# A change to a kernel

A Trainium2 kernel in raw Bass. Each change is traced through the code before it is run; then its result is given, and at the end why.

## The inputs

From the reference program:

~~~python
D_MODEL = 2048
BATCH = 1
SEQ = 256
DEPTH = 2
DEC_BATCH = 8
DEC_SEQ = 8
PAST_LEN = 2048
PAGE_SIZE = 128
N_META = 16
N_EVEN = (DEPTH + 1) // 2
N_ODD = DEPTH // 2
D_A = D_MODEL // 2
H_A = 8
BS_A = D_A // H_A
CONV_A = 4
C_RG = 8.0
D_B = D_MODEL // 2
H_B = 8
DK_B = D_B // H_B
DV_B = D_B // H_B
CHUNK_B = 64
LB_FLOOR = 1e-30
D_C = D_MODEL // 2
GROUP_C = 16
G_C = D_C // GROUP_C
P_C = 64
D_FF = ((8 * D_MODEL // 3 + 127) // 128) * 128
CONV_F = 3
EPS = 1e-6
EVEN_SPLITS = (D_A, D_A, D_B, D_B, D_B, D_B)
EVEN_SPLIT_IDX = tuple(int(v) for v in np.cumsum(EVEN_SPLITS)[:-1])
kernel_name = "hybrid_rglru_hgrn2_s5_convffn_step"
F32 = jnp.float32
~~~

The reference program's inputs, by name, type and shape:

~~~text
x_prompt: float32 [1, 256, 2048]
x_sample: float32 [8, 8, 2048]
state_a_conv: float32 [1, 8, 3, 1024]
state_a_h: float32 [1, 8, 1024]
state_b_S: float32 [1, 8, 8, 128, 128]
state_c_re: float32 [1, 8, 64, 64]
state_c_im: float32 [1, 8, 64, 64]
state_ffn_conv: float32 [2, 8, 2, 5504]
meta_tokens: float32 [16, 2048]
g_mix: float32 [2, 2048]
w_in_e: float32 [1, 2048, 6144]
conv_a_w: float32 [1, 4, 1024]
conv_a_b: float32 [1, 1024]
w_ra: float32 [1, 8, 128, 128]
b_ra: float32 [1, 8, 128]
w_ia: float32 [1, 8, 128, 128]
b_ia: float32 [1, 8, 128]
lam_a: float32 [1, 1024]
lb_logits: float32 [1, 1024]
gn_b: float32 [1, 1024]
w_out_e: float32 [1, 2048, 2048]
w_in_c: float32 [1, 2048, 1024]
lam_re: float32 [1, 64, 64]
lam_im: float32 [1, 64, 64]
log_dt: float32 [1, 64]
bmat_re: float32 [1, 64, 64, 16]
bmat_im: float32 [1, 64, 64, 16]
cmat_re: float32 [1, 64, 16, 64]
cmat_im: float32 [1, 64, 16, 64]
d_skip: float32 [1, 1024]
w_glu_v: float32 [1, 1024, 2048]
w_glu_g: float32 [1, 1024, 2048]
g_ffn: float32 [2, 2048]
w_up: float32 [2, 2048, 5504]
w_gate: float32 [2, 2048, 5504]
conv_f_w: float32 [2, 3, 5504]
conv_f_b: float32 [2, 5504]
w_down: float32 [2, 5504, 2048]
g_final: float32 [2048]
~~~

## The kernel

This version passes the check below. Parts that the changes do not touch are left out, as marked.

~~~python
import numpy as np
import concourse.bass as bass
from concourse import mybir
from contextlib import ExitStack
F32 = mybir.dt.float32
F32R = mybir.dt.float32r
U32 = mybir.dt.uint32
ALU = mybir.AluOpType
ACT = mybir.ActivationFunctionType
ds = bass.ds
P = 128
D = 2048
DC = D // P
META, SEQ = 16, 256
TP = META + SEQ
NS, LS = 8, 8
T = TP + NS * LS
DA = D // 2
HEADS = DA // P
# ... lines 20 to 23 left out
RING = 4
TILE_K = 8
TW = TILE_K * P
PARTS = [(0, 15), (15, 14), (29, 14)]
G5, C5, P5 = 64, 16, 64
# ... lines 29 to 35 stand in the diff
PCH = TP // CH
LEVELS = (0, 1, 2, 4, 8, 16, 32, 64, 128, 256)
NLV = len(LEVELS)
LVR, LVT = 16, NLV + 1
LV_HALF = {5: 1, 6: 2, 7: 4, 8: 5, 9: 7, 10: 8}
LV_END = {4: 0, 6: 3, 8: 6, 10: 9}
DECAYS = {2: (0, 168), 4: (168, 84), 8: (252, 42), 16: (294, 17), 32: (311, 8), 64: (319, 4), 128: (323, 2)}
POOL_HEAD, DVE_HEAD = 9, 12
# ... lines 44 to 53 stand in the diff
                  ("conv_f_w", 258), ("conv_f_b", 86),
                  ("conv_a_w", 32), ("conv_a_b", 8), ("b_ra", 8), ("b_ia", 8), ("lam_a", 8), ("lb", 8),
                  ("gn_b", 8), ("d_skip", 8), ("a_h", 64), ("a_conv", 192)):
# ... lines 57 to 59 left out
class Steps:
    def __init__(self, eng, sem):
        self.eng, self.sem, self.base, self.k, self.i, self.per = eng, sem, 0, 0, None, 0
    def then(self, ins):
        ins.then_inc(self.sem, 1)
        self.k += 1
        if self.i is None:
            self.eng.wait_ge(self.sem, self.base + self.k)
        else:
            self.eng.wait_ge(self.sem, self.i * self.per + (self.base + self.k))
# ... lines 70 to 73 left out
    def need(self, k):
        if self.i is None:
            self.eng.wait_ge(self.sem, self.base + k)
        else:
            self.eng.wait_ge(self.sem, self.i * self.per + (self.base + k))
    def enter(self, i, per, first=0):
        self.base += self.k - first * per
        self.k, self.i, self.per = 0, i, per
    def leave(self, end):
        assert self.k == self.per, (self.k, self.per)
        self.base += end * self.per
        self.k, self.i = 0, None
class Phase:
# ... lines 87 to 93 left out
    def group(self, i, r):
        return i * self.groups + (self.group0 + r)
    def bank(self, r):
# ... lines 97 to 120 left out
STORES_A = len(conv_row_parts(216, 24)) + 2
STORES_F = len(conv_row_parts(774, 86))
STORES_C = 4
def build(nc, a, o):
    PH, _ = plan()
    ctx = ExitStack()
    with ctx:
        def sb(name, shape, dt=F32):
            return ctx.enter_context(nc.sbuf_tensor(name, shape, dt))
        def sem(name):
            return ctx.enter_context(nc.semaphore(name))
# ... lines 132 to 136 left out
        ident = sb("ident", [P, P])
# ... lines 138 to 140 left out
        ssq = sb("ssq", [P, T])
        sq = sb("sq", [P, T])
        hlast = sb("hlast", [P, 1 + NS, HEADS])
        ncva = sb("ncva", [P, 1 + NS, 3, HEADS])
        tiny = sb("tiny", [P, 12, HEADS])
# ... lines 146 to 148 left out
        def place(name, shape, at, dt=F32):
# ... lines 150 to 153 left out
        act, at_h = place("act", [P, 16, 2, T], 0, F32R)
        h, at_u = place("h", [P, DC, 2, T], at_h, F32R)
        def union(at, *items):
            out = []
            for name, shape in items:
                t, at = place(name, shape, at)
                out.append(t)
            return out
# ... lines 162 to 168 left out
        slot_bytes = 2 * T * 4
        sqj, tsq, tss, DG = union(0, ("sqj", [P, 3, 4, D // 4]), ("tsq", [P, 3, 4]), ("tss", [P, 4]), ("DG", [P, 3, P]))
        XC, RT = union(14 * slot_bytes, ("XC", [P, T]), ("RT", [P, T]))
        UPW = 2 + TP + NS * (2 + LS)
        UP, CV, GT, AC, SF, NCF, srow, orow = union(
            at_u, ("UP", [P, UPW]), ("CV", [P, UPW]), ("GT", [P, T]), ("AC", [P, T]),
            ("SF", [P, NS * 2, FFC]), ("NCF", [P, 1 + NS, 2, FFC]), ("srow", [P, 6, P]), ("orow", [P, 7, P]))
# ... lines 176 to 194 stand in the diff
        CTs5 = (CT1, CT2, CT3, CT4)
        GS, VT = union(at_u, ("GS", [P, T]), ("VT", [P, T]))
        yg, yo = union(at_u, ("yg", [P, 2, T]), ("yo", [P, 3, D]))
        wide = [ctx.enter_context(nc.psum_tensor(f"banks{4 * i}", [P, 4, 512], F32)) for i in range(2)]
        bank = [wide[i // 4][:, i % 4, :] for i in range(8)]
        BA = (bank[3], bank[4])
        BM = (bank[5], bank[6])
# ... lines 202 to 209 left out
        evac = sem("evac")
# ... lines 211 to 213 left out
        ms_done = sem("ms_done")
# ... lines 215 to 223 left out
        out_dma = sem("out_dma")
# ... lines 225 to 233 left out
        wr_in, ss_in, s_out = sem("wr_in"), sem("ss_in"), sem("s_out")
        up_in, cv0, cv2, gelu, prod = sem("up_in"), sem("cv0"), sem("cv2"), sem("gelu"), sem("prod")
        sf_in, sf_t, sf_c = sem("sf_in"), sem("sf_t"), sem("sf_c")
# ... lines 237 to 246 stand in the diff
        flat = lambda x: x.rearrange("(c p) -> c p", p=P)
        rowsets = [
            [(a["g_mix"].rearrange("l (c p) -> (l c) p", p=P), 32), (a["g_ffn"].rearrange("l (c p) -> (l c) p", p=P), 32),
             (flat(a["g_final"]), 16)],
# ... lines 251 to 258 left out
        def x_columns(eng, g):
            xp, xsm = a["x_prompt"][0], a["x_sample"].rearrange("s t d -> (s t) d")
            cols = slice(g * (D // 4), (g + 1) * (D // 4))
            for t, r0, r1, src in ((0, 0, META, a["meta_tokens"]), (0, META, P, xp[0:P - META]), (1, 0, P, xp[P - META:2 * P - META]),
                                   (2, 0, META, xp[2 * P - META:SEQ]), (2, META, META + NS * LS, xsm)):
                eng.dma_start(xin[r0:r1, t, cols], src[:, cols]).then_inc(x_in[g], 16)
# ... lines 265 to 276 left out
        def decays(h):
            if h == 1:
                return FM[:, 0:T]
            at, n = DECAYS[h]
# ... lines 281 to 285 left out
        EM_AT = {1: 0, 2: 168, 4: 252, 8: 294, 16: 311, 32: 319, 64: 323}
# ... lines 287 to 289 left out
        def by_block(t):
            prompt = t[:, 0:TP].rearrange("p (c i e) -> p e i c", i=CH // STEP, e=STEP)
            return prompt[:, :, 1:4, :], prompt[:, :, 0, :], t[:, TP:T].rearrange("p (s b e) -> p e b s", b=LS // STEP, e=STEP)
# ... lines 293 to 323 stand in the diff
            for g in (0, 2, 3):
                x_columns(e, g)
            def load(ph, i, j, w, k0, kn, c):
                e.wait_ge(split, ph.tile(i, j) + 1)
                e.dma_start(raw[:, j % RING, 0:kn * P].rearrange("p (k n) -> p k n", k=kn),
                            w[k0 * P:(k0 + kn) * P, ds(c, P)].rearrange("(k p) n -> p k n", p=P)) \
# ... lines 330 to 332 left out
            for j in range(12):
                load(ph, 0, j, a["w_in_e"][0], 8 * (j % 2), 8, columns[j // 2])
                if j == RING - 1:
                    e.dma_start(masks[:], a["c_masks"]).then_inc(rows_in, 16)
                    for q, sets in enumerate(rowsets):
                        r = 0
                        for src, n in sets if q else ():
                            e.dma_start(rows[r:r + n, q, :], src).then_inc(rows_in, 16)
# ... lines 341 to 367 left out
        def _(e):
# ... lines 369 to 478 left out
            first = PH["wout"]
# ... lines 480 to 491 left out
            def store_rows(src, parts, dst_p, dst_s):
                for q, r0, n, whose, to in parts:
                    dst = dst_p if whose == "p" else dst_s
# ... lines 495 to 575 left out
            def poles(b, j):
# ... lines 577 to 586 left out
                if (b, j) == (4, 0):
                    e.wait_ge(t5, 2)
                    for r in range(2):
                        for hb in range(2):
                            for g in range(2):
                                rowsl = slice(g * P5, (g + 1) * P5)
                                src = bank[3 + 2 * r + hb][rowsl].rearrange("p (q g c) -> p q g c", g=2, c=C5)[:, :, g, :]
                                sc.activation(C0[rowsl, r, 16 * hb:16 * hb + 16, :], src, ACT.Copy)
                    e.wait_ge(t5, 3)
                    sc.activation(st5.rearrange("p s r k -> p (s r k)"), bank[2], ACT.Copy).then_inc(c0_made, 1)
# ... lines 597 to 601 left out
            for i in range(4):
                for j in range(4):
# ... lines 604 to 606 left out
                    if (i, j) in BX_COPIED:
                        k = BX_COPIED.index((i, j))
                        for b in range(4):
                            r, hb = b // 2, b % 2
                            e.wait_ge(bt_t, 4 * k + b + 1)
                            sc.activation(BT[:, 4 * hb:4 * hb + 4, k, r, :], bank[2 + b].rearrange("p (j n) -> p j n", j=4),
                                          ACT.Copy).then_inc(bt_c, 1)
            e.wait_ge(bx_used, STEP)
            for g in range(2):
# ... lines 616 to 632 stand in the diff
                    e.wait_ge(act_lo, 16 + FFC + k - YS_RING + 1)
                ys = ys5[:, k % YS_RING]
                for to, x in zip(by_block(ys), blocked(bank[(4 + k) % 8][:, 0:STEP * XW])):
                    order = "p e i c -> p c i e" if len(to.shape) == 4 else "p e c -> p c e"
                    ins = sc.activation(to.rearrange(order), x.rearrange(order), ACT.Gelu_apprx_tanh)
# ... lines 638 to 650 stand in the diff
                    round_tile(ph, i, j)
                    if j % 2:
                        e.wait_ge(used, ph.tile(i, j) + 1 + CREDIT)
                        sc.activation(GS[:], bank[j][:, 0:T], ACT.Sigmoid).then_inc(gsig, 1)
# ... lines 655 to 665 stand in the diff
            for c in range(DC):
                e.wait_ge(y_t, c + 1)
                sc.activation(yo[:, 0:2, c * P:(c + 1) * P], bank[c % 2][:, 0:256].rearrange("p (a n) -> p a n", a=2), ACT.Copy)
                sc.activation(yo[0:64, 2, c * P:(c + 1) * P], bank[c % 2][0:64, 256:384], ACT.Copy).then_inc(y_c, 1)
                if c % 4 == 3:
                    c0, c1 = (c - 3) * P, (c + 1) * P
                    e.wait_ge(y_c, c + 1)
                    e.dma_start(o["y_prompt"][0, 0:P, c0:c1], yo[:, 0, c0:c1]).then_inc(out_dma, 16)
                    e.dma_start(o["y_prompt"][0, P:2 * P, c0:c1], yo[:, 1, c0:c1]).then_inc(out_dma, 16)
                    e.dma_start(o["y_sample"].rearrange("s t d -> (s t) d")[:, c0:c1], yo[0:64, 2, c0:c1]).then_inc(out_dma, 16)
            e.wait_ge(out_dma, 16 * (STORES_A + 2 * STORES_F + STORES_C + 12))
            e.wait_ge(s_out, 32 * HEADS + 16)
        @block.gpsimd
        def _(e):
            gp = nc.gpsimd
            st = Steps(e, pchain)
            def square(xc):
                st.then(gp.tensor_tensor(sq[:], xc, xc, ALU.mult))
                gp.tensor_tensor(ssq[:], ssq[:], sq[:], ALU.add).then_inc(ssq_added, 1)
            e.wait_ge(once, 1)
            e.wait_ge(rows_t, 9)
            with e.Fori(0, HEADS) as i:
                n = i + 1
                e.dma_start(WR[:, 0, :], a["w_ra"][0, ds(i, 1)].rearrange("a k n -> k (a n)")).then_inc(wr_in, 16)
                e.dma_start(WR[:, 1, :], a["w_ia"][0, ds(i, 1)].rearrange("a k n -> k (a n)")).then_inc(wr_in, 16)
# ... lines 691 to 695 left out
                e.wait_ge(evac, PH["head"].group(i, 1) + 1 + BANK_CREDIT)
                e.wait_ge(inter, i + 1)
                gp.tensor_tensor(QF[:], Q[:], FM[:], ALU.mult).then_inc(lv_ready, 1)
                for s in range(1, NLV - 1):
                    h, cols = LEVELS[s], level_cols(LEVELS[s])
                    e.wait_ge(lv_done, i * NLV + (s + 1))
                    by = lambda k: decays(h)[:, k:cols // h:2].unsqueeze(2).to_broadcast([P, cols // (2 * h), h])
# ... lines 703 to 708 left out
                    if s == 5:
# ... lines 710 to 712 left out
                        ends = st.mark(gp.tensor_tensor(FE[:], f, ones[:, 0:NS], ALU.mult))
# ... lines 714 to 719 left out
                gp.tensor_tensor(TVM[0:80], TV[0:80, 2:3, :].to_broadcast([80, NS, P]),
                                 M8[0:80].unsqueeze(2).to_broadcast([80, NS, P]), ALU.mult).then_inc(tvm, 1)
# ... lines 722 to 724 left out
                gp.tensor_tensor(IG[:, 1:T], IG[:, 1:T], RT[:, 1:T], ALU.mult).then_inc(b_ready, 1)
                st.leave(HEADS)
            def squares(ph, groups, norm):
                e.wait_ge(ms_done, norm)
                st.then(gp.memset(ssq[:], 0.0))
                with e.Fori(0, ph.bodies) as i:
                    st.enter(i, 2)
                    for r in range(2):
                        e.wait_ge(evac, ph.group(i, groups[r]) + 1 + BANK_CREDIT)
# ... lines 734 to 736 left out
            def load_past(l):
                src = a["state_ffn_conv"][l].rearrange("s r (c p) -> (s r c) p", p=P)
                for q in range(6):
                    w = min(P, 688 - q * P)
                    e.dma_start(srow[0:w, q, :], src[q * P:q * P + w]).then_inc(sf_in, 16)
# ... lines 742 to 745 left out
            e.wait_ge(ms_done, 2)
# ... lines 747 to 749 left out
            for r, n in enumerate(("bmat_re", "bmat_im")):
                e.dma_start(Bn[:, r], a[n][0].rearrange("(q g) p c -> (g p) q c", g=2)).then_inc(in5, 16)
            for r, n in enumerate(("cmat_re", "cmat_im")):
                e.dma_start(CN[:, r], a[n][0].rearrange("(j g) c p -> (g c) j p", g=8)).then_inc(in5, 16)
# ... lines 754 to 777 stand in the diff
            gp.memset(U5[:], 0.0).then_inc(u5_zero, 1)
            st.then(gp.memset(BX[:], 0.0))
            for g in range(2):
                rowsl = slice(g * P5, (g + 1) * P5)
                ins = gp.tensor_copy(diagonal(BX, g), B2[rowsl].rearrange("p r (j q) c -> p (r j) q c", q=4))
            ins.then_inc(bx_made, 1)
# ... lines 784 to 814 stand in the diff
        @block.vector
        def _(e):
# ... lines 817 to 824 left out
            def lo_of_x(c, g, hn):
                e.wait_ge(h_hi, hn)
                hi = part(h, c, 0).bitcast(F32)
                v.scalar_tensor_tensor(out=part(h, c, 1), in0=one(X, c), scalar=prm[:, ds(c + g, 1)], in1=hi,
                                       op0=ALU.mult, op1=ALU.subtract).then_inc(h_lo, 1)
            def norm_inverse(n):
                e.wait_ge(ms_done, n + 1)
# ... lines 832 to 834 left out
            v.memset(tiny[:, 11, 0:1], 0.0).then_inc(split, CREDIT)
            v.memset(tiny[:, 11, 1:2], 0.0).then_inc(used, CREDIT)
            v.memset(tiny[:, 11, 2:3], 0.0).then_inc(evac, BANK_CREDIT)
            v.memset(tiny[:, 11, 3:4], 0.0).then_inc(inter, 1)
            v.memset(tiny[:, 11, 4:5], 0.0).then_inc(s_done, NS)
            v.memset(tiny[:, 11, 5:6], 0.0).then_inc(s_out, 16)
# ... lines 841 to 843 left out
            for w in EM_AT:
                n = P // (2 * w)
                at = EM_AT[w]
# ... lines 847 to 906 left out
            def head(i, ended):
                n = i + 1
                def level(s):
                    h, src = LEVELS[s], BA[s % 2]
# ... lines 911 to 1030 left out
            first = PH["wout"]
# ... lines 1032 to 1108 left out
            def ffn(l, gnext, norm_next):
                for p, (f0, n) in enumerate(PARTS):
# ... lines 1111 to 1161 left out
                    end = last and l == 1
# ... lines 1163 to 1179 left out
            for i in range(ph.bodies):
                for j in range(4):
                    split_tile(ph, i, j)
                    if i == 0 and j == 1:
                        norm_inverse(NORMS["win"])
                        e.wait_ge(out_dma, 16 * (STORES_A + STORES_F))
                    if j % 2:
                        multiplied(ph, i, j)
                        e.wait_ge(u5_zero, 1)
# ... lines 1189 to 1252 stand in the diff
            for u in range(4):
# ... lines 1254 to 1261 stand in the diff
            ph = PH["glu"]
            with e.Fori(0, ph.bodies) as i:
                st.enter(i, 2)
                for j in range(4):
                    split_tile(ph, i, j)
                    if j % 2:
# ... lines 1268 to 1270 left out
                        v.tensor_tensor(one(X, c), one(X, c), VT[:], ALU.add).then_inc(evac, 2)
# ... lines 1272 to 1281 left out
        def _(e):
            pe = nc.tensor
            def tile(ph, i, j, kn, x, b, first, last, halfway=None, t0=0, before_last=None):
                e.wait_ge(split, ph.tile(i, j) + 1 + CREDIT)
                slot, out = j % RING, bank[b][:, t0:T]
# ... lines 1287 to 1352 left out
            def head(i, ended):
                n = i + 1
                for j in range(12):
# ... lines 1356 to 1362 left out
                    half = None
                    if j in LV_HALF:
                        half = lambda: level(i, LV_HALF[j])
                    elif j == 0 and ended:
                        half = lambda: keys_turned(i - 1)
# ... lines 1368 to 1435 left out
            for t in range(8):
                half = None
                if t == 0:
                    half = lambda: keys_turned(HEADS - 1)
                if t == 1:
                    half = lambda: end_of(HEADS - 1, 5)
# ... lines 1442 to 1458 left out
            def last_turned(l, qs):
                flat = NCF.rearrange("p s r f -> p (s r f)")
# ... lines 1461 to 1556 left out
            def win(i, first=False):
                for j in range(4):
# ... lines 1559 to 1562 left out
                    tile(ph, i, j, 8, from_h(8 * (j % 2)), ph.bank(j // 2), j % 2 == 0, j % 2 == 1)
                    if first and j == 1:
                        mean_squares(NORMS["win"])
                    if (i, j) in BX_TURNED:
                        tables(BX_TURNED.index((i, j)))
# ... lines 1568 to 1595 stand in the diff
                    e.wait_ge(ends5, k // 2 + 1)
# ... lines 1597 to 1612 stand in the diff
                for j in range(4):
                    free(ph, i, j)
# ... lines 1615 to 1620 stand in the diff
            past_turned(1, range(4, 6))
            with e.Fori(5, 8) as i:
                glu(i)
# ... lines 1624 to 1655 left out
~~~

## The check

Each version is built for the chip and then run in the instruction-level simulator with its race detector on. The run must end, and the outputs must be finite and agree with the reference within bounds. A version can fail by a data race, a semaphore race, a deadlock, NaN or inf, wrong values, a read of memory that it has not written, or a refusal by the build. The simulator fills memory that was never written with NaN and refuses most reads of bytes that still belong to an earlier tile.

## Change 1, to the kernel above

~~~diff
--- before.py
+++ after.py
@@ -29,7 +29,7 @@
 PAIRS = G5 // 2
 CH = 16
 STEP = 4
-BLK = 2 + CH + NS
+BLK = 1 + CH + NS
 XW = STEP * BLK
 QUARTER = PAIRS // 4
 DEAD = META - 2
@@ -44,10 +44,10 @@
 CREDIT = 4
 BANK_CREDIT = 3
 WOUT_BANK = (0, 1, 2, 4)
-YS_RING = 3
+YS_RING, SPREAD_RING = 3, 3
 BX_TURNED = [(0, 3), (1, 3), (2, 2), (3, 1)]
 BX_COPIED = [(1, 0), (2, 0), (2, 3), (3, 2)]
-POWERS = (1, 2, 3, 4, 8, 12, 16)
+POWERS = (1, 2, 3, 4, 8, 12, 16, 32, 48)
 COL = {}
 _n = 0
 for _name, _w in (("g_mix", 32), ("g_ffn", 32), ("g_final", 16),
@@ -176,19 +176,24 @@
         BT, BX, st5 = union(0, ("BT", [P, 8, STEP, 2, P]), ("BX", [P, 2, 8, P]), ("st5", [P, NS, 2, PAIRS]))
         cq, = union(14 * slot_bytes, ("cq", [P, PAIRS, C5]))
         cp, = union(at_u + 11424, ("cp", [P, PAIRS, C5]))
-        m0, m1 = union(0, ("m0", [P, 2, 16 * (1 + CH + NS)]), ("m1", [P, 2, 16 * (1 + CH + NS)]))
-        SC, cm5, fin5, ys5, sp5 = union(
-            8 * slot_bytes, ("SC", [P, PCH, 2, PAIRS]), ("cm5", [P, 2, 2, PAIRS]), ("fin5", [P, 1 + NS, 2, PAIRS]),
-            ("ys5", [P, YS_RING, T]), ("sp5", [P, 2, 2, 3, CH, QUARTER]))
-        cpq, = union(4 * 16 * P * STEP, ("cpq", [P, 2, 2, PAIRS, C5]))
-        xs, CT3, CT4 = union(at_h, ("xs", [P, 2, PAIRS, XW]), ("CT3", [P, 8, 2, P]), ("CT4", [P, 8, 2, P]))
+        m0, m1 = union(0, ("m0", [P, 2, QUARTER * BLK]), ("m1", [P, 2, QUARTER * BLK]))
+        SCt, g0, g1 = union(8 * slot_bytes, ("SCt", [P, 2, PAIRS, PCH]), ("g0", [P, 2, 3, 4, PAIRS]), ("g1", [P, 2, 3, 4, PAIRS]))
+        ys5, = union(8 * slot_bytes + 4352, ("ys5", [P, YS_RING, T]))
+        CT3 = BX.rearrange("p r j n -> p (r j) n").rearrange("p (j r) n -> p j r n", r=2)
+        xs, CT4, SC, fin5 = union(at_h, ("xs", [P, 2, PAIRS, XW]), ("CT4", [P, 8, 2, P]), ("SC", [P, PCH, 2, PAIRS]),
+                                  ("fin5", [P, 1 + NS, 2, PAIRS]))
+        cpq, = union(at_h + 4 * (2 * PAIRS * XW + 16 * P), ("cpq", [P, 2, 2, PAIRS, C5]))
+        io5o, = union(4 * 16 * P * STEP, ("io5o", [2 * PAIRS, 9, P]))
         U5, K5 = union(at_u, ("U5", [P, 8, STEP * XW]), ("K5", [P, STEP, 8, 2 * C5]))
+        sp5, = union(at_u, ("sp5", [P, SPREAD_RING, 2, QUARTER, 4, CH]))
+        sq5, = union(at_u + 4 * 8 * STEP * XW, ("sq5", [P, 2, QUARTER, 3, CH]))
         bp, bq = union(at_u + 4 * 8 * STEP * XW, ("bp", [P, PAIRS, C5]), ("bq", [P, PAIRS, C5]))
-        io5o, = union(at_u + 4096, ("io5o", [2 * PAIRS, 9, P]))
+        A64 = ncva.rearrange("p s r c -> p (s r c)")[:, 0:3 * PAIRS].rearrange("p (k q) -> p k q", k=3)
         at_f = at_u + 18080
-        CT1, CT2, C0, B2, AP5, eye5, tw5 = union(
+        CT1, CT2, C0, B2, AP5, eye5 = union(
             at_f, ("CT1", [P, 8, 2, P]), ("CT2", [P, 8, 2, P]), ("C0", [P, 2, PAIRS, C5]), ("B2", [P, 2, PAIRS, C5]),
-            ("AP5", [P, 3, len(POWERS), PAIRS]), ("eye5", [P, 2 * C5]), ("tw5", [P, 2, PAIRS]))
+            ("AP5", [P, 3, len(POWERS), PAIRS]), ("eye5", [P, 2 * C5]))
+        tw5, = union(at_u + 11424, ("tw5", [P, 2, PAIRS]))
         r5, CN, io5, Bn = union(at_f, ("r5", [PAIRS, 16, P]), ("CN", [P, 2, 8, P5]), ("io5", [2 * PAIRS, NS, P]),
                                 ("Bn", [P, 2, PAIRS, C5]))
         CX, = union(at_f, ("CX", [P, 2, 8, P]))
@@ -237,10 +242,11 @@
         nc_t, nc_c, nc_v = sem("nc_t"), sem("nc_c"), sem("nc_v")
         in5, a5v, a5a, t5, x5, x5a, x5v, st_in = (sem(n) for n in ("in5", "a5v", "a5a", "t5", "x5", "x5a", "x5v", "st_in"))
         a_made, b2_made, cx_made, c0_made, ap_made, ct_made = (sem(n) for n in ("a_made", "b2_made", "cx_made", "c0_made", "ap_made", "ct_made"))
+        ct4_zero, ct4_made = sem("ct4_zero"), sem("ct4_made")
         u5_zero, bx_made, bx_used, bt_t, bt_c, k_spread, k_made = (
             sem(n) for n in ("u5_zero", "bx_made", "bx_used", "bt_t", "bt_c", "k_spread", "k_made"))
-        scan5, carried, ends5, spread5, fin_made, fs_t, fs_c, y_made, y5g = (
-            sem(n) for n in ("scan5", "carried", "ends5", "spread5", "fin_made", "fs_t", "fs_c", "y_made", "y5g"))
+        scan5, kconv, quarters, fourth, carried, ends5, spread5, fin_made, fs_t, fs_c, y_made, y5g = (
+            sem(n) for n in ("scan5", "kconv", "quarters", "fourth", "carried", "ends5", "spread5", "fin_made", "fs_t", "fs_c", "y_made", "y5g"))
         gsig = sem("gsig")
         yg_done, y_t, y_c = sem("yg_done"), sem("y_t"), sem("y_c")
         block = ctx.enter_context(nc.Block())
@@ -293,31 +299,31 @@
         def blocked(t):
             steps = t.rearrange("p (e x) -> p e x", e=STEP)
             late = steps[:, :, 0:3 * BLK].rearrange("p e (i x) -> p e i x", x=BLK)
-            return (late[:, :, :, 1:1 + PCH], steps[:, :, 3 * BLK:3 * BLK + PCH],
-                    steps[:, :, BLK:3 * BLK].rearrange("p e (b x) -> p e b x", x=BLK)[:, :, :, 1 + PCH:1 + PCH + NS])
+            return (late[:, :, :, 0:PCH], steps[:, :, 3 * BLK:3 * BLK + PCH],
+                    steps[:, :, BLK:3 * BLK].rearrange("p e (b x) -> p e b x", x=BLK)[:, :, :, PCH:BLK])
         def diagonal(t, g):
             return t.rearrange("p a b (q g c) -> p (a b) q g c", q=4, g=2)[g * P5:(g + 1) * P5, :, :, g, :]
         def power(k, plane):
             return AP5[:, plane, k, :].unsqueeze(2).to_broadcast([P, PAIRS, C5])
-        def times_power(eng, st, src, k, r, first, second, out):
-            other = 2 * r if out is BX else 2 - 2 * r
-            eng.tensor_tensor(first, src[:, r], power(k, 1), ALU.mult)
-            st.then(eng.tensor_tensor(second, src[:, 1 - r], power(k, other), ALU.mult))
-        def into_blocks(eng, r, first, second, out):
+        def times_power(eng, st, src, k, r, first, second, planes, j0=0, j1=8):
+            q = slice(4 * j0, 4 * j1)
+            eng.tensor_tensor(first, src[:, r, q], power(k, 1)[:, q], ALU.mult)
+            st.then(eng.tensor_tensor(second, src[:, 1 - r, q], power(k, planes[r])[:, q], ALU.mult))
+        def into_blocks(eng, first, second, plane):
             for g in range(2):
                 rowsl = slice(g * P5, (g + 1) * P5)
-                plane = out[:, r] if out is BX else out[:, :, r, :]
                 to = plane.rearrange("p j (q g c) -> p j q g c", q=4, g=2)[rowsl, :, :, g, :]
                 view = lambda t: t[rowsl].rearrange("p (j q) c -> p j q c", q=4)
                 ins = eng.tensor_tensor(to, view(first), view(second), ALU.add)
             return ins
+        OF_B, OF_C = (0, 2), (2, 0)
         def take_x(copy, j):
-            src = wide[j % 2]
+            src = wide[(j + 1) % 2]
             dst = xs[:, :, 4 * j:4 * j + 4, :].rearrange("p r q x -> p q r x")
             x = src[:, :, 0:2 * XW].rearrange("p q (r x) -> p q r x", r=2)
-            copy(dst[:, :, :, BLK:BLK + 1 + PCH], x[:, :, :, 0:1 + PCH])
+            copy(dst[:, :, :, BLK:BLK + PCH], x[:, :, :, 0:PCH])
             copy(dst[:, :, :, 2 * BLK:XW], x[:, :, :, BLK:3 * BLK])
-            return copy(dst[:, :, :, 0:BLK], x[:, :, :, 3 * BLK - 1:XW - 1])
+            return copy(dst[:, :, :, 0:BLK], x[:, :, :, 3 * BLK:XW])
         @block.sync
         def _(e):
             e.dma_start(ident[:], a["c_ident"]).then_inc(consts_in, 16)
@@ -616,17 +622,22 @@
                 ins = sc.activation(K5.rearrange("p k j n -> p (k j) n")[:, :, g * C5:(g + 1) * C5],
                                     bank[6].rearrange("p (m c) -> p m c", c=C5), ACT.Copy, scale=masks[:, g:g + 1])
             ins.then_inc(k_spread, 1)
-            for j in (0, 2, 4, 5, 6, 7):
+            for j in range(8):
                 e.wait_ge(x5, j + 1)
                 take_x(lambda to, x: sc.activation(to, x, ACT.Copy), j).then_inc(x5a, 1)
-            e.wait_ge(scan5, 2)
+            e.wait_ge(scan5, 4)
             sc.activation(fin5[:, 1:1 + NS].rearrange("p s r q -> p r q s"), xs[:, :, :, XW - NS:XW], ACT.Copy)
+            e.wait_ge(quarters, 1)
+            sc.activation(SCt[:, :, :, 0:PCH:4], SC[:, 0:PCH:4].rearrange("p c r q -> p r q c"), ACT.Copy).then_inc(fourth, 1)
+            sc.activation(fin5[:, 0], SC[:, PCH - 1], ACT.Copy).then_inc(fin_made, 1)
+            e.wait_ge(kconv, 1)
             e.wait_ge(carried, 1)
-            sc.activation(fin5[:, 0], SC[:, PCH - 1], ACT.Copy).then_inc(fin_made, 1)
-            for u in range(4):
+            e.wait_ge(fourth, 1)
+            def ends(u):
                 q = slice(u * QUARTER, (u + 1) * QUARTER)
-                sc.activation(xs[:, :, q, 3 * BLK + 1:3 * BLK + PCH], SC[:, 0:PCH - 1, :, q].rearrange("p c r q -> p r q c"),
-                              ACT.Copy).then_inc(ends5, 1)
+                sc.activation(sp5[:, u % SPREAD_RING, :, :, 3, :], SCt[:, :, q, 0:CH], ACT.Copy).then_inc(ends5, 1)
+            for u in range(SPREAD_RING):
+                ends(u)
             for k in range(8):
                 e.wait_ge(y_made, k + 1)
                 if k >= YS_RING:
@@ -638,13 +649,8 @@
                 ins.then_inc(y5g, 1)
                 e.wait_ge(y5g, k + 1)
                 sc.activation(act[:, k, 0, :], ys, ACT.Copy).then_inc(act_hi, 1)
-            for s in range(9):
-                e.wait_ge(fs_t, s + 1)
-                sc.activation(io5o[:, s, :], BM[s % 2][0:2 * PAIRS, 0:P], ACT.Copy).then_inc(fs_c, 1)
-            e.wait_ge(fs_c, 9)
-            for r, (np_, ns_) in enumerate((("p_c_re", "s_c_re"), ("p_c_im", "s_c_im"))):
-                e.dma_start(o[np_][0, 0].rearrange("(q g) p -> q (g p)", g=2), io5o[32 * r:32 * r + 32, 0, :]).then_inc(out_dma, 16)
-                e.dma_start(o[ns_][0].rearrange("s (q g) p -> q s (g p)", g=2), io5o[32 * r:32 * r + 32, 1:9, :]).then_inc(out_dma, 16)
+                if k == 1:
+                    ends(3)
             ph = PH["glu"]
             def glu(i):
                 for j in range(4):
@@ -655,11 +661,19 @@
                         hi_of_x(ph, i, j, COL["g_ffn"] + DC, i * 2 + j // 2)
             with e.Fori(0, 4) as i:
                 glu(i)
+            for s in range(9):
+                e.wait_ge(fs_t, s + 1)
+                sc.activation(io5o[:, s, :], BM[s % 2][0:2 * PAIRS, 0:P], ACT.Copy).then_inc(fs_c, 1)
+            e.wait_ge(fs_c, 9)
+            for r, (np_, ns_) in enumerate((("p_c_re", "s_c_re"), ("p_c_im", "s_c_im"))):
+                e.dma_start(o[np_][0, 0].rearrange("(q g) p -> q (g p)", g=2), io5o[32 * r:32 * r + 32, 0, :]).then_inc(out_dma, 16)
+                e.dma_start(o[ns_][0].rearrange("s (q g) p -> q s (g p)", g=2), io5o[32 * r:32 * r + 32, 1:9, :]).then_inc(out_dma, 16)
             past_copied(1, range(0, 4))
             glu(4)
             past_copied(1, range(4, 6))
             with e.Fori(5, 8) as i:
                 glu(i)
+            e.wait_ge(out_dma, 16 * (STORES_A + STORES_F + STORES_C))
             ffn(1, None)
             norm_root(NORMS["final"])
             e.wait_ge(out_dma, 16 * (STORES_A + 2 * STORES_F + STORES_C))
@@ -754,24 +768,27 @@
             for r, n in enumerate(("state_c_re", "state_c_im")):
                 e.dma_start(io5[32 * r:32 * r + 32], a[n][0].rearrange("s (q g) p -> q s (g p)", g=2)).then_inc(in5, 16)
             e.wait_ge(a_made, 1)
-            def pole_product(n, a, b):
-                re, im = AP5[:, 1], AP5[:, 2]
-                gp.tensor_tensor(tw5[:, 0], re[:, a], re[:, b], ALU.mult)
-                st.then(gp.tensor_tensor(tw5[:, 1], im[:, a], im[:, b], ALU.mult))
-                st.then(gp.tensor_tensor(re[:, n], tw5[:, 0], tw5[:, 1], ALU.subtract))
-                gp.tensor_tensor(tw5[:, 0], re[:, a], im[:, b], ALU.mult)
-                st.then(gp.tensor_tensor(tw5[:, 1], im[:, a], re[:, b], ALU.mult))
-                st.then(gp.tensor_tensor(im[:, n], tw5[:, 0], tw5[:, 1], ALU.add))
-            for n, (a5, b5) in enumerate(((0, 0), (1, 0), (1, 1), (3, 3), (4, 3), (4, 4))):
-                pole_product(n + 1, a5, b5)
+            def pole_product(to, a, b):
+                gp.tensor_tensor(tw5[:, 0], a[0], b[0], ALU.mult)
+                st.then(gp.tensor_tensor(tw5[:, 1], a[1], b[1], ALU.mult))
+                st.then(gp.tensor_tensor(to[0], tw5[:, 0], tw5[:, 1], ALU.subtract))
+                gp.tensor_tensor(tw5[:, 0], a[0], b[1], ALU.mult)
+                st.then(gp.tensor_tensor(tw5[:, 1], a[1], b[0], ALU.mult))
+                st.then(gp.tensor_tensor(to[1], tw5[:, 0], tw5[:, 1], ALU.add))
+            at = lambda n: (AP5[:, 1, n], AP5[:, 2, n])
+            for n, (a5, b5) in enumerate(((0, 0), (1, 0), (1, 1), (3, 3), (4, 3), (4, 4), (6, 6), (7, 6))):
+                pole_product(at(n + 1), at(a5), at(b5))
+            pole_product((A64[:, 1], A64[:, 2]), at(7), at(7))
             st.then(gp.tensor_scalar(AP5[:, 0], AP5[:, 2], -1.0, None, ALU.mult))
+            st.then(gp.tensor_scalar(A64[:, 0], A64[:, 2], -1.0, None, ALU.mult))
             gp.tensor_copy(tw5[:, 0], AP5[:, 1, 0]).then_inc(ap_made, 1)
+            e.wait_ge(ap_made, 1)
             e.wait_ge(c0_made, 1)
             for n, to in ((1, CT1), (2, CT2)):
                 st.then(gp.memset(to[:], 0.0))
                 for r in range(2):
-                    times_power(gp, st, C0, n - 1, r, cp[:], cq[:], to)
-                    st.then(into_blocks(gp, r, cp, cq, to))
+                    times_power(gp, st, C0, n - 1, r, cp[:], cq[:], OF_C)
+                    st.then(into_blocks(gp, cp, cq, to[:, :, r, :]))
             squares(PH["down02"], (0, 1), 2)
             e.wait_ge(evac, PH["win"].group(0, 0) + BANK_CREDIT)
             e.wait_ge(out_dma, 16 * (STORES_A + STORES_F))
@@ -784,31 +801,30 @@
             e.wait_ge(bx_made, 1)
             ip, iq = (BT[:, :, STEP - 1, r, 0:4 * C5].rearrange("p j (q c) -> p j q c", q=4) for r in range(2))
             for k in range(1, STEP):
-                times_power(gp, st, B2, k - 1, 0, bp[:], bq[:], BX)
+                times_power(gp, st, B2, k - 1, 0, bp[:], bq[:], OF_B)
                 gp.tensor_tensor(ip, B2[:, 1].rearrange("p (j q) c -> p j q c", q=4), power(k - 1, 1).rearrange("p (j q) c -> p j q c", q=4), ALU.mult)
                 st.then(gp.tensor_tensor(iq, B2[:, 0].rearrange("p (j q) c -> p j q c", q=4),
                                          power(k - 1, 2).rearrange("p (j q) c -> p j q c", q=4), ALU.mult))
                 e.wait_ge(bx_used, k)
-                into_blocks(gp, 0, bp, bq, BX)
+                into_blocks(gp, bp, bq, BX[:, 0])
                 for g in range(2):
                     rowsl = slice(g * P5, (g + 1) * P5)
                     to = BX[:, 1].rearrange("p j (q g c) -> p j q g c", q=4, g=2)[rowsl, :, :, g, :]
                     ins = gp.tensor_tensor(to, ip[rowsl], iq[rowsl], ALU.add)
                 ins.then_inc(bx_made, 1)
                 e.wait_ge(bx_made, k + 1)
+            e.wait_ge(bx_used, STEP)
+            e.wait_ge(ms_done, 3)
+            for j0 in (0, 4):
+                first, second = (t[:, 0:16 * C5].rearrange("p (q c) -> p q c", c=C5) for t in (sq, ssq))
+                for r in range(2):
+                    times_power(gp, st, C0, 2, r, first, second, OF_C, j0, j0 + 4)
+                    st.then(into_blocks(gp, first, second, CT3[:, j0:j0 + 4, r, :]))
+            gp.memset(sq[:, 0:1], 0.0).then_inc(ct_made, 1)
             e.wait_ge(evac, PH["glu"].group(0, 0) + BANK_CREDIT)
-            gp.tensor_copy(xs[:, :, :, BLK + 1 + PCH:2 * BLK], st5.rearrange("p s r q -> p r q s")).then_inc(st_in, 1)
-            e.wait_ge(bx_used, STEP)
-            for n, to in ((3, CT3), (4, CT4)):
-                gp.memset(to[:], 0.0)
-                for r in range(2):
-                    times_power(gp, st, C0, n - 1, r, cpq[:, r, 0], cpq[:, r, 1], to)
-                for r in range(2):
-                    ins = into_blocks(gp, r, cpq[:, r, 0], cpq[:, r, 1], to)
-                ins.then_inc(ct_made, 1)
-                e.wait_ge(ct_made, n - 2)
+            gp.tensor_copy(xs[:, :, :, BLK + PCH:2 * BLK], st5.rearrange("p s r q -> p r q s")).then_inc(st_in, 1)
+            gp.memset(CT4[:], 0.0).then_inc(ct4_zero, 1)
             e.wait_ge(y_made, 8)
-            e.wait_ge(out_dma, 16 * (STORES_A + STORES_F + STORES_C))
             load_past(1)
             squares(PH["glu"], (1, 3), 3)
             squares(PH["down12"], (0, 1), 4)
@@ -1189,64 +1205,86 @@
                         for to, x, y in zip(blocked(U5[:, i * 2 + j // 2, :]), by_block(bank[ph.bank(j // 2)]), by_block(rs)):
                             ins = v.tensor_tensor(to, x, y, ALU.mult)
                         ins.then_inc(evac, 1)
+            e.wait_ge(ap_made, 1)
+            for r in range(2):
+                times_power(v, st, C0, 3, r, cpq[:, r, 0], cpq[:, r, 1], OF_C)
+            e.wait_ge(ct4_zero, 1)
+            for r in range(2):
+                ins = into_blocks(v, cpq[:, r, 0], cpq[:, r, 1], CT4[:, :, r, :])
+            ins.then_inc(ct4_made, 1)
             e.wait_ge(k_spread, 1)
             for j in range(8):
                 ins = v.scalar_tensor_tensor(out=K5[:, 0, j, :], in0=eye5[:], scalar=col("d_skip", j), in1=K5[:, 0, j, :],
                                              op0=ALU.mult, op1=ALU.add)
             ins.then_inc(k_made, 1)
-            for j in (1, 3):
-                e.wait_ge(x5, j + 1)
-                take_x(v.tensor_copy, j).then_inc(x5v, 1)
-            def scan_half(half):
-                q = slice(16 * half, 16 * half + 16)
+            e.wait_ge(ct4_made, 1)
+            e.wait_ge(st_in, 1)
+            def complex_step(prod0, prod1, re, ims, prev):
+                v.tensor_tensor(prod0, re, prev, ALU.mult)
+                st.then(v.tensor_tensor(prod1[:, ::-1], ims[:, ::-1], prev, ALU.mult))
+                st.then(v.tensor_tensor(prod0, prod0, prod1, ALU.add))
+            def scan_quarter(u):
+                q = slice(u * QUARTER, (u + 1) * QUARTER)
+                e.wait_ge(x5a, 2 * u + 2)
                 for i in range(1, 4):
                     n = PCH if i == 1 else PCH + NS
-                    prev, cur = (xs[:, :, q, BLK * k + 1:BLK * k + 1 + n] for k in (i - 1, i))
-                    A0 = AP5[:, 1:2, 3, q].unsqueeze(3).to_broadcast([P, 2, 16, n])
-                    A1 = AP5[:, 0::2, 3, q].unsqueeze(3).to_broadcast([P, 2, 16, n])
-                    m = lambda t: t[:, :, 0:16 * n].rearrange("p r (q c) -> p r q c", c=n)
-                    v.tensor_tensor(m(m0), A0, prev, ALU.mult)
-                    st.then(v.tensor_tensor(m(m1)[:, ::-1], A1[:, ::-1], prev, ALU.mult))
-                    st.then(v.tensor_tensor(m(m0), m(m0), m(m1), ALU.add))
+                    prev, cur = (xs[:, :, q, BLK * k:BLK * k + n] for k in (i - 1, i))
+                    A0 = AP5[:, 1:2, 3, q].unsqueeze(3).to_broadcast([P, 2, QUARTER, n])
+                    A1 = AP5[:, 0::2, 3, q].unsqueeze(3).to_broadcast([P, 2, QUARTER, n])
+                    m = lambda t: t[:, :, 0:QUARTER * n].rearrange("p r (q c) -> p r q c", c=n)
+                    complex_step(m(m0), m(m1), A0, A1, prev)
                     if i < 3:
                         st.then(v.tensor_tensor(cur, cur, m(m0), ALU.add))
                     else:
-                        e.wait_ge(x5, 8)
                         v.tensor_tensor(SC[:, :, :, q].rearrange("p c r q -> p r q c"), cur[:, :, :, 0:PCH], m(m0)[:, :, :, 0:PCH], ALU.add)
                         v.tensor_tensor(cur[:, :, :, PCH:n], cur[:, :, :, PCH:n], m(m0)[:, :, :, PCH:n], ALU.add).then_inc(scan5, 1)
-                        e.wait_ge(scan5, half + 1)
-            e.wait_ge(st_in, 1)
-            e.wait_ge(x5v, 2)
-            e.wait_ge(x5a, 2)
-            scan_half(0)
-            e.wait_ge(x5a, 6)
-            scan_half(1)
-            with e.Fori(0, PCH - 1) as i:
-                st.enter(i, 3)
-                end = lambda c: SC[:, ds(c, 1)].rearrange("p a r q -> p r (a q)")
-                v.tensor_tensor(cm5[:, 0], AP5[:, 1:2, 6, :].to_broadcast([P, 2, PAIRS]), end(i), ALU.mult)
-                st.then(v.tensor_tensor(cm5[:, 1, ::-1], AP5[:, 0::2, 6, :][:, ::-1], end(i), ALU.mult))
-                st.then(v.tensor_tensor(cm5[:, 0], cm5[:, 0], cm5[:, 1], ALU.add))
-                st.then(v.tensor_tensor(end(i + 1), end(i + 1), cm5[:, 0], ALU.add))
-                st.leave(PCH - 1)
-            v.memset(tiny[:, 11, 6:7], 0.0).then_inc(carried, 1)
-            e.wait_ge(ct_made, 2)
+                        e.wait_ge(scan5, u + 1)
+            for u in range(4):
+                scan_quarter(u)
+            e.wait_ge(x5, 8)
+            group = SC[:, 1:PCH].rearrange("p (g m) r q -> p r g m q", m=4)
+            four = [P, 2, 4, PAIRS]
+            for m in range(1, 4):
+                complex_step(g0[:, :, 0], g1[:, :, 0], AP5[:, 1:2, 6, :].unsqueeze(2).to_broadcast(four),
+                             AP5[:, 0::2, 6, :].unsqueeze(2).to_broadcast(four), group[:, :, :, m - 1, :])
+                st.then(v.tensor_tensor(group[:, :, :, m, :], group[:, :, :, m, :], g0[:, :, 0], ALU.add))
+            for g in range(4):
+                complex_step(g0[:, :, 0, 0], g1[:, :, 0, 0], A64[:, 1:2, :].to_broadcast([P, 2, PAIRS]), A64[:, 0::2, :], SC[:, 4 * g])
+                ins = v.tensor_tensor(SC[:, 4 * g + 4], SC[:, 4 * g + 4], g0[:, :, 0, 0], ALU.add)
+                if g < 3:
+                    st.then(ins)
+            ins.then_inc(quarters, 1)
+            e.wait_ge(quarters, 1)
+            full = [P, 3, 4, PAIRS]
+            enters = lambda r: SC[:, 0:CH:4, r, :].unsqueeze(1).to_broadcast(full)
+            by = lambda plane: AP5[:, plane, 6:9, :].unsqueeze(2).to_broadcast(full)
+            for r in range(2):
+                v.tensor_tensor(g0[:, r], by(1), enters(r), ALU.mult)
+                ins = v.tensor_tensor(g1[:, r], by(2 * r), enters(1 - r), ALU.mult)
+            st.then(ins)
+            flat = lambda t: t.rearrange("p r m g q -> p (r m g q)")
+            st.then(v.tensor_tensor(flat(g0), flat(g0), flat(g1), ALU.add))
+            for r in range(2):
+                ins = v.tensor_tensor(SCt[:, r, :, 1:PCH].rearrange("p q (g m) -> p m g q", m=4)[:, 0:3],
+                                      SC[:, 1:PCH, r, :].rearrange("p (g m) q -> p m g q", m=4)[:, 0:3], g0[:, r], ALU.add)
+            ins.then_inc(carried, 1)
+            e.wait_ge(carried, 1)
+            e.wait_ge(fourth, 1)
+            e.wait_ge(kconv, 1)
             def spread(u):
-                q = slice(u * QUARTER, (u + 1) * QUARTER)
-                full = [P, 3, CH, QUARTER]
+                q, slot = slice(u * QUARTER, (u + 1) * QUARTER), sp5[:, u % SPREAD_RING]
+                if u >= SPREAD_RING:
+                    e.wait_ge(y_made, 2 * (u - SPREAD_RING) + 2)
+                full = [P, QUARTER, 3, CH]
+                S = lambda r: SCt[:, r, q, 0:CH].unsqueeze(2).to_broadcast(full)
+                A = lambda plane: AP5[:, plane, 3:6, q].rearrange("p i q -> p q i").unsqueeze(3).to_broadcast(full)
                 for r in range(2):
-                    S = lambda k: SC[:, 0:CH, k, q].unsqueeze(1).to_broadcast(full)
-                    A = lambda plane: AP5[:, plane, 3:6, q].unsqueeze(2).to_broadcast(full)
-                    v.tensor_tensor(sp5[:, r, 0], A(1), S(r), ALU.mult)
-                    ins = v.tensor_tensor(sp5[:, r, 1], A(2 * r), S(1 - r), ALU.mult)
+                    v.tensor_tensor(slot[:, r, :, 0:3, :], A(1), S(r), ALU.mult)
+                    ins = v.tensor_tensor(sq5[:, r], A(2 * r), S(1 - r), ALU.mult)
                 st.then(ins)
-                for r in range(2):
-                    ins = v.tensor_tensor(sp5[:, r, 0], sp5[:, r, 0], sp5[:, r, 1], ALU.add)
-                st.then(ins)
-                for r in range(2):
-                    to = xs[:, r, q, 0:3 * BLK].rearrange("p q (i x) -> p i x q", x=BLK)[:, :, 2:2 + CH, :]
-                    ins = v.tensor_tensor(to, to, sp5[:, r, 0], ALU.add)
-                ins.then_inc(spread5, 1)
+                both = slot[:, :, :, 0:3, :].rearrange("p r q i c -> p (r q) i c")
+                v.tensor_tensor(both, both, sq5.rearrange("p r q i c -> p (r q) i c"), ALU.add).then_inc(spread5, 1)
+                e.wait_ge(spread5, u + 1)
             def y_lo(k):
                 e.wait_ge(act_hi, 16 + FFC + k + 1)
                 v.tensor_tensor(act[:, k, 1, :], ys5[:, k % YS_RING], act[:, k, 0, :].bitcast(F32), ALU.subtract).then_inc(act_lo, 1)
@@ -1254,8 +1292,6 @@
                 if u == 3:
                     y_lo(0)
                     y_lo(1)
-                if u:
-                    e.wait_ge(spread5, u)
                 spread(u)
             for k in range(2, 8):
                 y_lo(k)
@@ -1568,28 +1604,40 @@
             win(0, True)
             for i in range(1, ph.bodies):
                 win(i)
-            e.wait_ge(evac, PH["glu"].group(0, 0) + BANK_CREDIT)
+            e.wait_ge(evac, PH["glu"].group(0, 0) + BANK_CREDIT - 2)
             e.wait_ge(bt_c, 4 * STEP)
             e.wait_ge(k_spread, 1)
             for j in range(8):
-                if j == 2 or j in (4, 5, 6, 7):
-                    e.wait_ge(x5a, {2: 1, 4: 2, 5: 2, 6: 3, 7: 4}[j])
-                if j in (3, 5):
-                    e.wait_ge(x5v, j // 2)
+                if j == 1:
+                    e.wait_ge(evac, PH["glu"].group(0, 0) + BANK_CREDIT)
+                if j >= 2:
+                    e.wait_ge(x5a, j - 1)
                 for r in range(2):
                     for t in range(STEP):
                         for q in range(4):
-                            ins = pe.matmul(wide[j % 2][:, q, r * XW:(r + 1) * XW], BT[32 * q:32 * q + 32, j, STEP - 1 - t, r, :],
+                            ins = pe.matmul(wide[(j + 1) % 2][:, q, r * XW:(r + 1) * XW], BT[32 * q:32 * q + 32, j, STEP - 1 - t, r, :],
                                             U5[32 * q:32 * q + 32, j, t * XW:(t + 1) * XW], start=t == 0, stop=t == STEP - 1)
                 ins.then_inc(x5, 1)
             e.wait_ge(k_made, 1)
-            e.wait_ge(x5a, 6)
+            e.wait_ge(x5a, 8)
+            YB = lambda k: bank[(4 + k) % 8]
             for j in range(8):
                 for t in range(STEP):
                     for q in range(4):
-                        pe.matmul(bank[(4 + j) % 8][32 * q:32 * q + 32, t * XW:STEP * XW], K5[32 * q:32 * q + 32, t, j, :],
-                                  U5[32 * q:32 * q + 32, j, 0:(STEP - t) * XW], start=t == 0, stop=False)
-            e.wait_ge(ct_made, 2)
+                        ins = pe.matmul(YB(j)[32 * q:32 * q + 32, t * XW:STEP * XW], K5[32 * q:32 * q + 32, t, j, :],
+                                        U5[32 * q:32 * q + 32, j, 0:(STEP - t) * XW], start=t == 0, stop=False)
+            ins.then_inc(kconv, 1)
+            def read_out(k, t, r, q, out, states, stop):
+                return pe.matmul(out, CTs5[t][:, k, r, 32 * q:32 * q + 32], states, start=False, stop=stop)
+            e.wait_ge(ct_made, 1)
+            e.wait_ge(ct4_made, 1)
+            for k in range(8):
+                if k % 2 == 0:
+                    e.wait_ge(scan5, k // 2 + 1)
+                for t in range(STEP):
+                    for r in range(2):
+                        for q in range(4):
+                            read_out(k, t, r, q, YB(k)[32 * q:32 * q + 32, t * XW:t * XW + 3 * BLK], xs[:, r, 4 * k + q, 0:3 * BLK], False)
             for k in range(8):
                 if k % 2 == 0:
                     e.wait_ge(spread5, k // 2 + 1)
@@ -1597,16 +1645,10 @@
                 for t in range(STEP):
                     for r in range(2):
                         for q in range(4):
-                            ins = pe.matmul(bank[(4 + k) % 8][32 * q:32 * q + 32, t * XW:(t + 1) * XW],
-                                            CTs5[t][:, k, r, 32 * q:32 * q + 32], xs[:, r, 4 * k + q, 0:XW], start=False,
-                                            stop=t == STEP - 1 and r == 1)
+                            out = YB(k)[32 * q:32 * q + 32, t * XW:(t + 1) * XW].rearrange("p (i x) -> p i x", x=BLK)[:, :, 1:PCH]
+                            ins = read_out(k, t, r, q, out, sp5[:, k // 2 % SPREAD_RING, r, 4 * (k % 2) + q],
+                                           t == STEP - 1 and r == 1)
                 ins.then_inc(y_made, 1)
-            e.wait_ge(y5g, 3)
-            e.wait_ge(fin_made, 1)
-            for s in range(9):
-                if s >= 2:
-                    e.wait_ge(fs_c, s - 1)
-                pe.transpose(BM[s % 2][0:2 * PAIRS, 0:P], fin5[:, s].rearrange("p r q -> p (r q)"), ident[:]).then_inc(fs_t, 1)
             e.wait_ge(act_lo, 16 + FFC + 8)
             ph = PH["glu"]
             def glu(i):
@@ -1615,6 +1657,12 @@
                     tile(ph, i, j, 8, from_act(0), j, True, True, None, DEAD)
             with e.Fori(0, 4) as i:
                 glu(i)
+            e.wait_ge(fin_made, 1)
+            for s in range(9):
+                if s >= 2:
+                    e.wait_ge(fs_c, s - 1)
+                pe.transpose(BM[s % 2][0:2 * PAIRS, 0:P], fin5[:, s].rearrange("p r q -> p (r q)"), ident[:]).then_inc(fs_t, 1)
+            e.wait_ge(fs_c, 9)
             e.wait_ge(sf_in, 16 * 6 * 2)
             past_turned(1, range(0, 4))
             glu(4)
~~~

### Trace

1. The hunks in order:
- BLK goes 26→25 (XW 100), SPREAD_RING is added, and POWERS gains 32 and 48.
- m0/m1, SCt/g0/g1, ys5, CT3 (now a view of BX), SC/fin5/cpq, io5o, sp5/sq5, A64 (in ncva) and tw5 are placed anew.
- Semaphores ct4_zero, ct4_made, kconv, quarters and fourth are added.
- `blocked`, `times_power`, `into_blocks` and `take_x` change, the last to `wide[(j + 1) % 2]`.
- Scalar takes all eight x copies, fills SCt and sp5 plane 3, and moves the final-state stores after glu(3).
- GpSimd gets more pole powers and CT3 through sq/ssq; it now only zeroes CT4.
- Vector builds CT4, scans by quarters, carries in groups of four, and spreads into sp5.
- PE shifts banks, signals kconv, reads out in two passes, and transposes fin5 later.

2. Layout. T=336 and PCH=17, so BLK=PCH+NS=25. `late[..., 0:PCH]` fills columns 0..16 and samples fill 17..24 of blocks 1 and 2. Four steps make 400 fp32, inside one bank. `take_x` sends x block 3 (chunk step 0) to xs block 0, x block 0 to xs block 1 without its sample columns, and x blocks 1..2 to xs blocks 2..3. The skipped columns 42..49 come from `xs[:, :, :, BLK + PCH:2 * BLK]`, which GpSimd fills from st5. Every xs column has a writer.

3. Bytes from at_h: xs 0..25600, CT4 to 33792, SC to 38144, fin5 to 40448. cpq starts at 4*(6400+2048)=33792 and ends at 41984, below 43008. It overlaps SC and fin5. Vector waits `ct4_made` after its last cpq read before writing SC; fin5 follows `scan5` 4. Is h still being read when Vector fills cpq? Vector has evacuated the last win group, whose data depends on the last h matmul. Scalar's first xs write follows x5=1, a PE instruction after all win matmuls; the Trainium skill (TensorE) says matmuls complete in program order.

4. Bytes from 0: m0/m1 take 2*1600=3200, inside BT j=0 (4096 per j). Quarter 0 waits `x5a` 2, so j=0 has been consumed. SCt 21504..25856 and g0/g1 to 32000 lie in BT j=5..7; Vector waits `x5` 8 first, and Scalar waits `quarters`. ys5 25856..29888 overlaps g0/g1, but Scalar waits `carried`. act slots 0..7 end at 21504, so SCt survives for spread(3).

5. From at_u: sp5 is 3*2*8*4*16*4=12288, within U5's 12800; sq5 takes 3072 of K5's 4096. Both spread writers wait `kconv`, which PE raises on the final K5/U5 matmul. load_past(1) overlaps sp5 and sq5 through srow, but waits `y_made` 8, reached only after spread5=4 and all readouts. Placing tw5 at 11424 overlays cp; the new `e.wait_ge(ap_made, 1)` closes the last tw5 write before cp. It also lies in srow; layer 0's reads of srow are in left-out lines.
The AP5 union ends at at_u+46240, 512 bytes further than before. The total of the place region is left out, so no sum can be formed.

6. PE j=0 starts with evac two short. It reads `U5[.., 0, ..]`, filled by win body 0, and writes banks 4..7. Win's banks come from an unseen `bank` method. BX tables use banks 2..5 and K uses 6 during the same phase; both are awaited through bt_c and k_spread. Their concurrency fits win's last two groups lying in banks 0 or 1, though the line is unseen. j=1 waits the full evac; j=2 reuses banks 4..7 after x5a=1; j=7 waits x5a=6, which covers j=5.

7. CT3. `bx_used` STEP precedes the overwrite. BX is zero off the diagonal, and both matrices use the same `(q g c)` pattern, so the j/r reinterpretation keeps the zeros. Each half writes planes of 4 j with [P,16,16] temporaries, 256 ≤ 336. The win norm's ssq is protected by ms_done 3, and the next squares call comes later. Plane pairs OF_C=(2,0) and OF_B=(0,2) equal the old expressions.
CT4 uses index 3, power 4. Vector's C0 read is ordered through u5_zero, which GpSimd raises after c0_made. GpSimd zeroes CT4 before ct4_zero; no cycle, since its evac wait needs only Vector's finished win loop.

8. Powers: indices 6,7,8 are 16,32,48 by (4,4), (6,6), (7,6); A64 is 32*32. Both negated planes are written before ap_made. A64 replaces ncva bytes whose earlier transposes are in left-out lines; a_made comes in a later phase than the wout stores.

9. Scan trips. u=0: i=1 uses n=17, i=2 and i=3 use n=25, with samples entering from block 1. u=3 waits x5a=8. Group stage: `SC[:, 1:PCH]` is 16 chunks, g=4, m=4. m=1..3 add A16 times the previous chunk. Then g=0 updates SC[4] from SC[0] with A64, and g=3 updates SC[16] from SC[12]. The fill writes SCt chunk 4g+1+m for m=0..2 with powers 16, 32, 48 times SC[4g]; chunks 0,4,..,16 come from Scalar. The two sets are disjoint and cover 17. Real parts take plane 0 (-im) times im, imaginary parts plane 2 times re: correct. The operands have at most three free dimensions.

10. Readout. First pass: blocks 0..2 take xs blocks 0..2, samples included. Second: columns `1:PCH` take sp5, i=0..2 being powers 4,8,12 times the previous chunk's end and i=3 that end itself. Moving shape 4x16 matches output 4x16. Bits were set by the K5 t=0 start matmul over all 400 columns in each quadrant, so these add. kconv waits x5a 8, so no pending copy reads those banks.

11. Ring: u=0,1,2 fill slots 0..2. u=3 reuses slot 0, read by k=0 and k=1; Vector waits `y_made` 2 and Scalar calls `ends(3)` after its own y_made 2. PE at k=6 waits spread5=4 and, for ends5, 4. Vector's y_lo(0), y_lo(1) need act_hi from Scalar k=0,1, which need only y_made 1,2. Scalar k=3 needs y_lo(0). No cycle.

12. fin5 late. It occupies h slots 14..15; glu 0..3 write h slots 0..7. PE waits `fs_c` 9 before glu(4), so slot 14 is untouched until read. Banks 5 and 6 were freed by act_lo 8; GS and VT read banks 0..3. The removed GpSimd wait guarded io5o's old place.

13. No fault was found. The riskiest new access is sp5 over live U5, closed by `e.wait_ge(kconv, 1)` on both writers. Residual doubt rests on unseen win banks, the srow and ncva timing, and region size. The forecast is that the version passes.

Verdict before the run: it passes the check (chance of passing: 77 in 100).

### Result

The version passed the check. It also gave the right result on a Trainium2 chip.

## Why change 1 passed

A near version read memory that it had not written, or went out of bounds:

~~~text
RuntimeError: Attempt to read data for sbuf tensor CT3_106 (id: 77) accessed memory that's potentially conflicting with
  - BX_96 (line 150, 
~~~

From that version to this one:

~~~diff
--- before.py
+++ after.py
@@ -180,5 +180,5 @@
         SCt, g0, g1 = union(8 * slot_bytes, ("SCt", [P, 2, PAIRS, PCH]), ("g0", [P, 2, 3, 4, PAIRS]), ("g1", [P, 2, 3, 4, PAIRS]))
         ys5, = union(8 * slot_bytes + 4352, ("ys5", [P, YS_RING, T]))
-        CT3, = union(4 * 16 * P * STEP, ("CT3", [P, 8, 2, P]))
+        CT3 = BX.rearrange("p r j n -> p (r j) n").rearrange("p (j r) n -> p j r n", r=2)
         xs, CT4, SC, fin5 = union(at_h, ("xs", [P, 2, PAIRS, XW]), ("CT4", [P, 8, 2, P]), ("SC", [P, PCH, 2, PAIRS]),
                                   ("fin5", [P, 1 + NS, 2, PAIRS]))
~~~

It holds because `CT3 = BX.rearrange(...)` makes CT3 a view of BX. The build of CT3 writes only diagonal blocks: `into_blocks` touches `[rowsl, :, :, g, :]`, and this change gives CT3 no memset. Its off-diagonal elements are the zeros of `st.then(gp.memset(BX[:], 0.0))`, kept because every BX write uses the same `(q g c)` pattern. `read_out` takes `CTs5[t][:, k, r, 32 * q:32 * q + 32]` on all 128 partitions, so it reads those zeros too.

The near version declared CT3 as its own tensor at 4*16*P*STEP = 32768. BT holds 8*4*2*128*4 = 32768 bytes, so BX starts at exactly that byte. The zeros were there, but they had been written as BX. The message says so: a read of `CT3_106` conflicts with `BX_96`. The reading instruction is likely the `read_out` matmul; the message does not name it. The rule, that most reads of bytes must go through the tensor that wrote them, comes from the message and the stated check, not from a skill page.

Order is kept by `e.wait_ge(bx_used, STEP)` before the overwrite and `e.wait_ge(ct_made, 1)` before the read. This version also ran correctly on the chip; the near one on a chip: not run.

The trace in hindsight. Step 7 decided it: BX "is zero off the diagonal" and "the j/r reinterpretation keeps the zeros". It closed the value question but did not say that a separate CT3 tensor on those bytes would be refused, and step 13 ranked sp5 over U5 as riskiest instead. Step 5 (region total, layer 0's reads of srow), step 6 (the unseen `bank` method) and step 8 (reads of ncva, and the phase order around `a_made`) rested on left-out lines. The pass settles that the region fits; for the bank and timing doubts it shows no fault on the simulated run, and the correct chip result agrees.

To carry over. When a change drops a memset and reuses zeros left by an earlier tensor on the same bytes, check both that every later write keeps the same zero pattern and that the new name is a view of the tensor that wrote them.
